# A change to a kernel

A Trainium2 kernel in Tile. Each change is traced through the code before it is run; then its result is given, and at the end why.

## The inputs

From the reference program:

~~~python
D_MODEL = 1024
BATCH = 1
SEQ = 2048
DEPTH = 1
DEC_BATCH = 8
DEC_SEQ = 1
PAST_LEN = 16384
PAGE_SIZE = 128
A_WIDTH = D_MODEL
A_GROUPS = 8
A_GROUP_DIM = A_WIDTH // A_GROUPS
A_CHUNK = 128
B_HEADS = 8
B_HEAD_DIM = D_MODEL // B_HEADS
B_KEY = B_HEADS * B_HEAD_DIM
B_VAL = B_HEADS * B_HEAD_DIM
CONV_W = 4
CONV_DIM = 2 * B_KEY + B_VAL
B_CHUNK = 64
IN_SIZES = (A_WIDTH, A_WIDTH, A_WIDTH, CONV_DIM, B_VAL, B_HEADS, B_HEADS, D_MODEL, D_MODEL)
IN_DIM = 3 * A_WIDTH + CONV_DIM + B_VAL + 2 * B_HEADS + 2 * D_MODEL
EPS = 1e-6
kernel_name = "hybrid_gmlp_gated_deltanet_decode_step"
_first_inputs = setup_inputs
_narrow_inputs = setup_inputs
~~~

The reference program's inputs, by name, type and shape:

~~~text
x_prompt: float32 [1, 2048, 1024]
x_sample: float32 [8, 1, 1024]
state_gdn: float32 [1, 8, 8, 128, 128]
state_conv: float32 [1, 8, 3, 3072]
pre_norm: float32 [1, 1024]
w_in: float32 [1, 1024, 9232]
gmlp_norm: float32 [1, 1024]
w_spatial: float32 [1, 8, 128, 128]
b_spatial: float32 [1, 8, 128]
conv_w: float32 [1, 4, 3072]
a_log: float32 [1, 8]
dt_bias: float32 [1, 8]
gdn_norm: float32 [1, 128]
w_proj_a: float32 [1, 1024, 1024]
w_proj_b: float32 [1, 1024, 1024]
w_out: float32 [1, 1024, 1024]
post_norm: float32 [1, 1024]
~~~

## The kernel

This version passes the check below. Parts that the changes do not touch are left out, as marked.

~~~python
from collections import deque
from contextlib import ExitStack
import concourse.bass as bass
from concourse import mybir
F32 = mybir.dt.float32
F32R = mybir.dt.float32r
I32 = mybir.dt.int32
AF = mybir.ActivationFunctionType
ALU = mybir.AluOpType
AX = mybir.AxisListType
PSUM = bass.MemoryType.PSUM
DRAM = bass.MemoryType.DRAM
P = 128
KB = 8
NH = 8
NS = 8
EPS = 1e-6
HALF = 1024
WT = [1024, 1032]
TB3 = [(0, 344), (344, 344), (688, 336)]
TBS = [[(0, 512), (512, 512)], [(0, 344), (344, 344), (688, 344)]]
STRIDE = 2850
PIN = True
def hybrid_step(tc, d):
    nc = tc.nc
    if PIN:
        mm = lambda *a, **k: tc.keep_in_program_order(nc.tensor.matmul(*a, **k))
        transpose = lambda *a, **k: tc.keep_in_program_order(nc.tensor.transpose(*a, **k))
    else:
        mm, transpose = nc.tensor.matmul, nc.tensor.transpose
    top = ExitStack()
    cp = top.enter_context(tc.tile_pool(name="cp", bufs=1))
    ap = top.enter_context(tc.tile_pool(name="apool", bufs=1))
    wp = top.enter_context(tc.tile_pool(name="wp", bufs=2))
    tp = top.enter_context(tc.tile_pool(name="tp", bufs=3))
    dp = top.enter_context(tc.tile_pool(name="dp", bufs=1, space=DRAM))
    pa = top.enter_context(tc.tile_pool(name="pa", bufs=3, space=PSUM))
    dma = nc.sync.dma_start
    def big():
        return tp.tile([P, 3, 344], F32, tag="big", name="big", bufs=4)
    flat = lambda t: t.rearrange("p a b -> p (a b)")
    cst = cp.tile([P, 4 * P + 48], F32, name="cst")
    dma(cst, d["cst"])
    ident = cst[:, 0:P]
    uinc = cst[:, P:2 * P]
    ustr = cst[:, 2 * P:3 * P]
    ones = uinc[:, P - 1:P].to_broadcast([P, P])
    maskadd = cst[:, 3 * P:4 * P]
    fold = cst[0:32, 4 * P:4 * P + 16]
    idc = cst[:, 4 * P + 16:4 * P + 48]
    vecs = cp.tile([P, 17], F32, name="vecs")
    dma(vecs, d["vecs"])
    preg = vecs[:, 0:8]
    gmlpg = vecs[:, 8:16]
    gdng = vecs[:, 16:17]
    hb = cp.tile([P, 32], F32, name="hb")
    dma(hb, d["hvec"].partition_broadcast(P))
    dtb = hb[:, 8:16]
    ws00 = hb[:, 16:24]
    bs0 = hb[:, 24:32]
    convw = cp.tile([P, 24, 4], F32, name="convw")
    dma(convw, d["convw"])
    nea = cp.tile([P, 8], F32, name="nea")
    S = cp.tile([P, NH, P], F32, name="S")
    nc.gpsimd.memset(S, 0.0)
    hist = cp.tile([P, 24, 3], F32, name="hist")
    nc.gpsimd.memset(hist, 0.0)
    rx = cp.tile([P, 17], F32, name="rx")
    ssx = cp.tile([P, 17], F32, name="ssx")
    nc.gpsimd.memset(ssx[:, 16:17], 1.0)
    qs = cp.tile([P, 24, NS], F32, name="qs")
    zbs = cp.tile([P, NH, NS], F32, name="zbs")
    abs_d = dp.tile([NS, 16], F32, name="abs_d")
    nwt = cp.tile([P, 64], F32, name="nwt")
    m_sp = [[dp.tile([P, WT[f]], F32, name=f"m{f}_{g}") for g in range(8)] for f in range(2)]
    ya_sp = [dp.tile([8, P, WT[f]], F32, name=f"ya{f}") for f in range(2)]
    yb_sp = [dp.tile([8, P, WT[f]], F32, name=f"yb{f}") for f in range(2)]
    g_sp = [[[dp.tile([P, WT[f]], F32, name=f"g{f}_{s}_{j}") for j in range(8)] for s in range(2)] for f in range(2)]
    t1_sp = [[dp.tile([P, WT[f]], F32, name=f"t1{f}_{j}") for j in range(8)] for f in range(2)]
    mg_sp = [dp.tile([8, P, WT[f]], F32, name=f"mg{f}") for f in range(2)]
    gc_sp = [dp.tile([64, P], F32, name=f"gc{f}") for f in range(2)]
    def rsqrt(y, x, n, pp=P):
        t = nwt[:pp, :n]
        nc.vector.tensor_scalar(t.bitcast(I32), x.bitcast(I32), 1, None, ALU.logical_shift_right)
        nc.vector.tensor_scalar(y.bitcast(I32), t.bitcast(I32), -1, 0x5F3759DF, ALU.mult, ALU.add)
        for _ in range(3):
            nc.vector.tensor_tensor(t, y, y, ALU.mult)
            nc.vector.scalar_tensor_tensor(t, t, -0.5, x, ALU.mult, ALU.mult)
            nc.vector.scalar_tensor_tensor(y, t, 1.5, y, ALU.add, ALU.mult)
    bgq, chq, smq, cvq = deque(), deque(), deque(), deque()
    ended = set()
    def advance(q):
        while q:
            try:
                next(q[0])
                return True
            except StopIteration:
                q.popleft()
        return False
    def step():
        a = advance(chq)
        b = advance(smq)
        c = advance(cvq)
        return advance(bgq) or a or b or c
    def drain():
        while step():
            pass
    class Job:
        def __init__(self, w, acts, tbs, evac, pre=None, mid=None, m=P):
            self.w, self.acts, self.tbs, self.evac, self.pre, self.mid, self.m = w, acts, tbs, evac, pre, mid, m
            self.raw = self.hi = self.lo = self.ahead = None
        def last(self, b):
            return b == len(self.tbs) - 1
    def load(j):
        if j.raw is None:
            j.raw = wp.tile([P, KB, P], F32, tag="raw", name="raw", bufs=1)
            dma(j.raw[:, :, :j.m], j.w)
    def split(j):
        if j.hi is None:
            load(j)
            j.hi = wp.tile([P, KB, P], F32R, tag="hi", name="hi")
            j.lo = wp.tile([P, KB, P], F32R, tag="lo", name="lo")
            m = j.m
            nc.scalar.activation(j.hi[:, :, :m], j.raw[:, :, :m], AF.Copy)
            nc.vector.tensor_tensor(j.lo[:, :, :m], j.raw[:, :, :m], j.hi[:, :, :m].bitcast(F32), ALU.subtract)
    streamed = [0]
    def products(j, b):
        off, w = j.tbs[b]
        ah, al = j.acts
        ps = pa.tile([P, 512], F32, tag="acc", name="acc")
        out = ps[:j.m, :w]
        i = 0
        for k in range(KB):
            for wt, at in ((j.hi, ah), (j.hi, al), (j.lo, ah)):
                nc.tensor.matmul(out, wt[:, k, :j.m], at[:, k, off:off + w], start=(i == 0), stop=(i == 23))
                i += 1
                streamed[0] += w
# ... lines 138 to 141 left out
        if j.mid:
            j.mid(b)
    def run(groups):
        jobs = [j for g in groups for j in g]
        pos = 0
        for g in groups:
            for j in g:
                split(j)
                if j.pre:
                    j.pre()
            last = g[-1]
            nxt = jobs[pos + len(g): pos + len(g) + 2]
            for b in range(len(last.tbs)):
                if g[0].ahead:
                    g[0].ahead(b)
                for j in g:
                    if b == 0 and nxt:
                        load(nxt[0])
                    if len(g) == 1:
                        if b == 1 and nxt:
                            split(nxt[0])
                    elif j is last and j.last(b) and nxt:
                        split(nxt[0])
                    products(j, b)
            pos += len(g)
    def wblk(i):
        return d["w_blk"][i]
    def new_set(pool, pre):
        return [pool.tile([P, KB, 1032], F32R, name=pre + n) for n in "hl"]
    def split_into(at, k, src, off, w):
        nc.scalar.activation(at[0][:, k, off:off + w], src, AF.Copy)
        nc.vector.tensor_tensor(at[1][:, k, off:off + w], src, at[0][:, k, off:off + w].bitcast(F32), ALU.subtract)
    def pieces(w):
        n = 1032 // w
        return [(k0, min(n, KB - k0)) for k0 in range(0, KB, n)]
    def piece(n, w):
        return flat(big())[:, :n * w].rearrange("p (k t) -> p k t", t=w)
    def build_h(f, off, w, at):
        pr = pa.tile([P, 512], F32, tag="acc", name="pr")
        a = 0
        while a < w:
            tt = off + a
            ti, r = divmod(tt, P)
            if f and tt >= HALF:
                n = NS
                col, r, pp = rx[0:NS, 16:17], 0, NS
            else:
                n = min(P - r, w - a, (HALF - tt))
                col, pp = rx[:, f * 8 + ti:f * 8 + ti + 1], P
            nc.tensor.matmul(pr[:, a:a + n], col.to_broadcast([pp, P]), ident[:pp, r:r + n], start=True, stop=True)
            a += n
        for k0, n in pieces(w):
            t = piece(n, w)
            dma(t, d[f"xT{f}"][k0:k0 + n, :, off:off + w].rearrange("k p t -> p k t"))
            for k in range(k0, k0 + n):
                tk = t[:, k - k0, :]
                nc.vector.scalar_tensor_tensor(tk, tk, preg[:, k:k + 1], pr[:, :w], ALU.mult, ALU.mult)
                split_into(at, k, tk, off, w)
    def src3(sp_):
        return lambda k, n, off, w: sp_[k:k + n, :, off:off + w].rearrange("k p t -> p k t")
    def build_y(src, off, w, at):
        for k0, n in pieces(w):
            t = piece(n, w)
            dma(t, src(k0, n, off, w))
            for k in range(k0, k0 + n):
                split_into(at, k, t[:, k - k0, :], off, w)
                yield
    def x_stats(i0, i1, pool, tag, bufs):
        for i in range(i0, i1):
            xt = pool.tile([P, 1024], F32, tag=tag, name="xt", bufs=bufs)
            if i < 16:
                dma(xt, d["x_tok"][i * P:(i + 1) * P, :])
                nc.scalar.activation(xt, xt, AF.Square, accum_out=ssx[:, i:i + 1])
            else:
                dma(xt[0:NS], d["x_smp"])
                nc.scalar.activation(xt[0:NS], xt[0:NS], AF.Square, accum_out=ssx[0:NS, 16:17])
            yield
        n = i1 - i0
        nc.vector.tensor_scalar(ssx[:, i0:i1], ssx[:, i0:i1], 1.0 / 1024, EPS, ALU.mult, ALU.add)
        rsqrt(rx[:, i0:i1], ssx[:, i0:i1], n)
        yield
    main = ExitStack()
    sp = main.enter_context(tc.tile_pool(name="sp", bufs=1, reuse_waits="tile"))
    pg = main.enter_context(tc.tile_pool(name="pg", bufs=1, space=PSUM))
    def btile(tag, dt=F32, shape=(P, 8, P)):
        return sp.tile(list(shape), dt, tag=tag, name=tag, bufs=2 if tag == "AT" else 1)
    BT = ["E", "G", "M", "AT", "Y", "NV"]
    abraw = cp.tile([P, KB, 16], F32, name="abraw")
    dma(abraw, d["w_ab"])
    abw = cp.tile([P, KB, 32], F32R, name="abw")
    nc.scalar.activation(abw[:, :, 0:16], abraw, AF.Copy)
    nc.vector.tensor_tensor(abw[:, :, 16:32], abraw, abw[:, :, 0:16].bitcast(F32), ALU.subtract)
    nc.scalar.activation(nea, hb[:, 0:8], AF.Exp)
    nc.vector.tensor_scalar(nea, nea, -1.0, None, ALU.mult)
    class ABJob:
        pass
    hc = [{}, {}]
    def ab_products(off, w, at, ab_sb):
        ps = pa.tile([P, 512], F32, tag="acc", name="acc")
        for k in range(KB):
            for i, t in enumerate(at):
                nc.tensor.matmul(ps[0:32, :w], abw[:, k, :], t[:, k, off:off + w], start=(k == 0 and i == 0), stop=(k == KB - 1 and i == 1))
        nc.scalar.activation(ab_sb[:, off:off + w], ps[0:32, :w], AF.Copy)
    def decays(f, ab_sb):
        def hct(n):
            t = sp.tile([P, 64], F32, tag=n, name=n, bufs=2)
            hc[f][n] = t
            return t
        pc = pg.tile([P, 512], F32, tag="tr", name="pc")
        for n in range(8):
            mm(pc[:, n * 16:(n + 1) * 16], ab_sb[:, n * P:(n + 1) * P], fold, start=True, stop=True)
        if f:
            mm(pc[0:NS, 128:144], ab_sb[:, HALF:HALF + NS], fold, start=True, stop=True)
            st = sp.tile([NS, 16], F32, tag="st", name="st")
            nc.vector.tensor_copy(st, pc[0:NS, 128:144])
# ... lines 257 to 259 left out
        beta, g = hct("beta"), hct("g")
        v3 = lambda t: t.rearrange("p (n h) -> p n h", h=8)
        nc.vector.tensor_tensor(v3(g), pv[:, :, 0:8], dtb.unsqueeze(1).to_broadcast([P, 8, 8]), ALU.add)
        nc.scalar.activation(v3(beta), pv[:, :, 8:16], AF.Exp, scale=-1.0)
        softplus_sigmoid(g, beta, nea.unsqueeze(1).to_broadcast([P, 8, 8]), v3)
        yield
        pc = pg.tile([P, 512], F32, tag="tr", name="pc")
        mm(pc[:, 0:64], uinc, g, start=True, stop=True)
        mm(pc[:, 64:128], ustr, g, start=True, stop=True)
        gcol, neg, edl = hct("gcol"), hct("neg"), hct("edl")
        nc.vector.tensor_copy(gcol, pc[:, 0:64])
        nc.scalar.activation(neg, pc[:, 0:64], AF.Exp)
        nc.scalar.activation(edl, pc[:, 64:128], AF.Exp)
        nc.vector.tensor_scalar(neg, neg, -1.0, None, ALU.mult)
        yield
        pc = pg.tile([P, 512], F32, tag="tr", name="pc")
        transpose(pc[0:64, 0:P], gcol, ident)
        gr = sp.tile([64, P], F32, tag="gr", name="gr")
# ... lines 278 to 280 left out
    def softplus_sigmoid(g, beta, neab, v3):
        pp, w = g.shape[0], g.shape[1]
        s = sp.tile([P, 64], F32, tag="sg0", name="sg0")[:pp, :w]
        s2 = sp.tile([P, 64], F32, tag="sg1", name="sg1")[:pp, :w]
        p = sp.tile([P, 64], F32, tag="sg2", name="sg2")[:pp, :w]
        e = sp.tile([P, 64], F32, tag="sg3", name="sg3")[:pp, :w]
        nc.vector.tensor_scalar(beta, beta, 1.0, None, ALU.add)
        nc.vector.reciprocal(beta, beta)
        nc.vector.scalar_tensor_tensor(s, g, -1.0, g, ALU.mult, ALU.min)
        nc.scalar.activation(e, s, AF.Exp)
        nc.vector.tensor_scalar(s, e, 2.0, None, ALU.add)
        nc.vector.reciprocal(s, s)
        nc.vector.tensor_tensor(s, s, e, ALU.mult)
        nc.vector.tensor_tensor(s2, s, s, ALU.mult)
        nc.vector.tensor_scalar(p, s2, 1.0 / 15, None, ALU.mult)
        for c in (13, 11, 9, 7, 5, 3):
            nc.vector.scalar_tensor_tensor(p, p, 1.0 / c, s2, ALU.add, ALU.mult)
        nc.vector.scalar_tensor_tensor(p, p, 1.0, s, ALU.add, ALU.mult)
        nc.vector.tensor_scalar(g, g, 0.0, None, ALU.max)
        nc.vector.scalar_tensor_tensor(g, p, 2.0, g, ALU.mult, ALU.add)
        nc.vector.tensor_tensor(v3(g), v3(g), neab, ALU.mult)
    def v_rows(f, g, vT, vt, ssv):
        for gi in range(2):
            tr = pg.tile([P, 512], F32, tag="tr" if gi == 0 else "kq", name="vtr")
            for n in range(4):
                c = gi * 4 + n
                transpose(tr[:, n * P:(n + 1) * P], vT[:, c * P:(c + 1) * P], ident)
            nc.vector.tensor_copy(vt[:, gi * 4:gi * 4 + 4, :], tr.rearrange("p (n c) -> p n c", c=P))
            for n in range(4):
                c = gi * 4 + n
                junk = sp.tile([P, P], F32, tag="junk", name="junk", bufs=2)
                nc.scalar.activation(junk, tr[:, n * P:(n + 1) * P], AF.Square, accum_out=ssv[:, c * 8 + g:c * 8 + g + 1])
            yield
    def v_mix(f, vts, ssv, sv):
        xv = sp.tile([P, 8], F32, tag="xv", name="xv")
        rv = sp.tile([P, 8], F32, tag="rv", name="rv")
        nc.vector.tensor_reduce(xv, ssv.rearrange("p (n g) -> p n g", g=8), AX.X, ALU.add)
        nc.vector.tensor_scalar(xv, xv, 1.0 / 1024, EPS, ALU.mult, ALU.add)
        rsqrt(rv, xv, 8)
        yield
        if f:
            sq = sp.tile([P, 64], F32, tag="sq", name="sq")
            nc.scalar.activation(sq, sv.rearrange("p g b -> p (g b)"), AF.Square)
            pc = pg.tile([P, 512], F32, tag="tr", name="pc")
            for g in range(8):
                mm(pc[:, 0:NS], ones, sq[:, g * 8:g * 8 + 8], start=(g == 0), stop=(g == 7))
            xs = sp.tile([P, NS], F32, tag="xs", name="xs")
            rs = sp.tile([P, NS], F32, tag="rs", name="rs")
            nc.vector.tensor_scalar(xs, pc[:, 0:NS], 1.0 / 1024, EPS, ALU.mult, ALU.add)
            rsqrt(rs, xs, NS)
            nc.vector.tensor_tensor(sv, sv, rs.unsqueeze(1).to_broadcast([P, 8, NS]), ALU.mult)
            nc.vector.tensor_tensor(sv, sv, gmlpg.unsqueeze(2).to_broadcast([P, 8, NS]), ALU.mult)
            dma(d["o_vr"], sv)
            ms = sp.tile([P, 8, NS], F32, tag="ms", name="ms")
            nc.vector.tensor_tensor(ms, sv, ws00.unsqueeze(2).to_broadcast([P, 8, NS]), ALU.mult)
            nc.vector.tensor_tensor(ms, ms, bs0.unsqueeze(2).to_broadcast([P, 8, NS]), ALU.add)
            for g in range(8):
                dma(m_sp[f][g][:, HALF:HALF + NS], ms[:, g, :])
            yield
        for g in range(8):
            wst = sp.tile([P, P], F32, tag="r", name="wst", bufs=2)
            dma(wst, d["ws"][g])
            nc.gpsimd.affine_select(wst, wst, [[1, P]], ALU.is_ge, 0.0, base=0, channel_multiplier=-1)
            bb = sp.tile([P, P], F32, tag="w", name="bb", bufs=2)
            dma(bb, d["bs"][g:g + 1, :].partition_broadcast(P))
            nc.gpsimd.tensor_tensor(vts[g], vts[g], rv.unsqueeze(2).to_broadcast([P, 8, P]), ALU.mult)
            for _ in range(4 if g == 0 else 1):
                yield
            for gi in range(2):
                mx = pg.tile([P, 512], F32, tag="o" if gi == 0 else "kq", name="mx")
                for n in range(4):
                    mm(mx[:, n * P:(n + 1) * P], vts[g][:, gi * 4 + n, :], wst, start=True, stop=True)
                mo = sp.tile([P, 512], F32, tag="yT", name="mo", bufs=2)
                nc.vector.scalar_tensor_tensor(mo.rearrange("p (n t) -> p n t", t=P), mx.rearrange("p (n t) -> p n t", t=P), gmlpg[:, g:g + 1],
                                               bb.unsqueeze(1).to_broadcast([P, 4, P]), ALU.mult, ALU.add)
                dma(m_sp[f][g][:, gi * 512:(gi + 1) * 512], mo)
                yield
    def head(f, h, T):
        hcf = hc[f]
        col = lambda n, c: hcf[n][:, c * 8 + h:c * 8 + h + 1]
        kq = T["kq"]
        kT, qT = kq[:, 0, :], kq[:, 1, :]
        tk = lambda c: slice(c * P, (c + 1) * P)
        small = lambda n, bufs=1: sp.tile([P, 8], F32, tag="s_" + n, name="s_" + n, bufs=bufs)
        G, E = btile("G"), btile("E")
        dma(G, gc_sp[f].rearrange("(n h) t -> h n t", h=8)[h].partition_broadcast(P))
        ssk, ssq, so = small("ssk"), small("ssq"), small("so", 2)
        KD = sp.tile([P, 8, P], F32, tag="KD", name="KD", bufs=2)
        def turned(src, tag, gi):
            tr = pg.tile([P, 512], F32, tag=tag, name="trn")
            for n in range(4):
                transpose(tr[:, tk(n)], src[:, tk(gi * 4 + n)], ident)
            return tr
        def squares(tr, gi, acc):
            for n in range(4):
                c = gi * 4 + n
                junk = sp.tile([P, P], F32, tag="junk", name="junk", bufs=2)
                nc.scalar.activation(junk, tr[:, tk(n)], AF.Square, accum_out=acc[:, c:c + 1])
        for _ in range(0):
            yield
        yield
        for gi in range(2):
            tr = turned(kT, "tr", gi)
            squares(tr, gi, ssk)
            for n in range(4):
                c = gi * 4 + n
                nc.vector.tensor_scalar(KD[:, c, :], tr[:, tk(n)], col("edl", c), None, ALU.mult)
            yield
            squares(turned(qT, "kq", gi), gi, ssq)
            for c in range(gi * 4, gi * 4 + 4):
                tc.keep_in_program_order(nc.vector.scalar_tensor_tensor(E[:, c, :], G[:, c, :], col("gcol", c), maskadd, ALU.subtract, ALU.add))
            yield
        nk, bb, fe, rk, eg = small("nk"), small("bb", 2), small("fe", 2), small("rk"), small("eg", 2)
        nc.scalar.activation(E, E, AF.Exp)
        nc.scalar.activation(G, G, AF.Exp)
        nc.scalar.activation(eg, G[:, :, P - 1], AF.Copy)
        nc.vector.tensor_scalar(ssk, ssk, EPS, None, ALU.add)
        nc.vector.tensor_scalar(fe, ssq, EPS, EPS * P, ALU.add, ALU.mult)
        nc.vector.reciprocal(bb, ssk)
# ... lines 400 to 404 left out
        M, AT = btile("M"), btile("AT")
        parts = []
        def parted(c):
            kh = sp.tile([P, 2, P], F32R, tag="kh", name="kh", bufs=2)
            kl = sp.tile([P, 2, P], F32R, tag="kl", name="kl", bufs=2)
            nc.scalar.activation(kh, kq[:, :, tk(c)], AF.Copy)
            nc.gpsimd.tensor_tensor(kl, kq[:, :, tk(c)], kh.bitcast(F32), ALU.subtract)
            parts.append((kh, kl))
        parted(0)
        yield
        for c in range(8):
# ... lines 416 to 418 left out
            pk = pg.tile([P, 2, P], F32, tag="kq" if c % 2 else "tr", name="pk")
# ... lines 420 to 429 left out
        Yc = btile("Yc", shape=(P, 8, 32))
# ... lines 431 to 436 left out
        for l in range(31):
            bc = sp.tile([P, 8, 32], F32, tag="bc", name="bc", bufs=2)
# ... lines 439 to 448 left out
        Y = btile("Y")
        nc.gpsimd.memset(Y, 0.0)
        X2 = sp.tile([P, 8, 64], F32, tag="yT", name="X2", bufs=2)
        X, g2s = X2[0:64], X2
        nc.gpsimd.memset(X, 0.0)
        NV = btile("NV")
# ... lines 455 to 467 left out
        g1 = pg.tile([P, 8, 32], F32, tag="kq", name="g1")
# ... lines 469 to 475 left out
        p2 = pg.tile([P, 8, 32], F32, tag="kq", name="p2")
# ... lines 477 to 481 left out
        yt = sp.tile([32, 8, 32], F32, tag="Uc", name="yt")
# ... lines 483 to 487 left out
        g2 = pg.tile([P, 8, 64], F32, tag="kq", name="g2")
# ... lines 489 to 493 left out
        p3 = pg.tile([P, 8, 64], F32, tag="kq", name="p3")
# ... lines 495 to 499 left out
    def chain(f, h, kT, qT, KD, NV, AT, Y, zb, bb, fe, eg, so):
# ... lines 501 to 503 left out
        for gi in range(2):
            O = pg.tile([P, 4, P], F32, tag="o", name="O")
            for n in range(4):
                c = gi * 4 + n
                t = slice(c * P, (c + 1) * P)
                p1 = pg.tile([P, P], F32, tag="ch", name="p1", bufs=2)
                mm(p1, kT[:, t], Sh, start=True, stop=True)
                r = sp.tile([P, P], F32, tag="r", name="r", bufs=2)
                nc.vector.scalar_tensor_tensor(r, p1, col("neg", c), NV[:, c, :], ALU.mult, ALU.add)
                yield
                pz = pg.tile([P, P], F32, tag="ch", name="pz", bufs=2)
                mm(pz, Y[:, c, :], r, start=True, stop=True)
                mm(O[:, n, :], qT[:, t], Sh, start=True, stop=False)
                w = sp.tile([P, P], F32, tag="w", name="w", bufs=2)
                nc.scalar.activation(w, pz, AF.Copy, scale=bb[:, c:c + 1])
                yield
                pu = pg.tile([P, P], F32, tag="ch", name="pu", bufs=2)
# ... lines 521 to 524 left out
            OS = sp.tile([P, 4, P], F32, tag="OS", name="OS")
            rk = sp.tile([P, 4], F32, tag="s_rko", name="rko")
            cs = slice(gi * 4, gi * 4 + 4)
            for n in range(4):
                c = gi * 4 + n
                junk = sp.tile([P, P], F32, tag="junk", name="junk", bufs=2)
# ... lines 531 to 537 left out
            tr = pg.tile([P, 512], F32, tag="tr", name="otr")
            for n in range(4):
                transpose(tr[:, n * P:(n + 1) * P], OS[:, n, :], ident)
            yT = sp.tile([P, 512], F32, tag="yT", name="yT", bufs=2)
# ... lines 542 to 547 left out
    def conv_job(f, kind, h, acts, T, after=None):
        blk = kind * 8 + h
        st = {}
        def pre():
            if kind == 2:
                T["v"] = sp.tile([P, 1032], F32, tag="vT", name="vT")[:, 0:HALF]
            if kind == 1:
                T["kq"] = sp.tile([P, 2, HALF], F32, tag="kq", name="kq", bufs=2)
            st["raw"] = sp.tile([P, 3 + 1032], F32, tag="craw", name="craw", bufs=2)
            nc.gpsimd.tensor_copy(st["raw"][:, 0:3], hist[:, blk, :])
        def evac(b, ps, off, w):
            raw = st["raw"]
            nc.scalar.activation(raw[:, 3 + off:3 + off + w], ps[:, :w], AF.Copy)
            if not job.last(b):
                return
            nc.gpsimd.tensor_copy(hist[:, blk, :], raw[:, HALF:HALF + 3])
            if f:
                nc.gpsimd.tensor_copy(qs[:, blk, :], raw[:, HALF + 3:HALF + 3 + NS])
            cvq.append(conv(raw))
# ... lines 567 to 581 left out
    def zb_job(f, h, acts, T):
        def pre():
            T["zb"] = sp.tile([P, 1032], F32, tag="zb", name="zb", bufs=1)
        def evac(b, ps, off, w):
            zb = T["zb"]
            nc.scalar.activation(zb[:, off:off + w], ps[:, :w], AF.Silu)
            if b == 2 and f:
                nc.gpsimd.tensor_copy(zbs[:, h, :], zb[:, HALF:HALF + NS])
        return Job(wblk(48 + h), acts, TBS[f], evac, pre)
    def zu_jobs(f, g, acts):
        st = {}
        def pre():
            st["m"] = flat(big())
            dma(st["m"][:, :WT[f]], m_sp[f][g])
        def ez(b, ps, off, w):
            t = tp.tile([P, 512], F32, tag="t", name="t", bufs=2)
            nc.scalar.activation(t[:, :w], ps[:, :w], AF.Silu)
            m = st["m"][:, off:off + w]
            nc.gpsimd.tensor_tensor(m, m, t[:, :w], ALU.mult)
        def eu(b, ps, off, w):
            m = st["m"][:, off:off + w]
            nc.vector.tensor_tensor(m, ps[:, :w], m, ALU.mult)
            if job.last(b):
                dma(ya_sp[f][g], st["m"][:, :WT[f]])
        job = Job(wblk(g), acts, TBS[f], eu)
        return Job(wblk(16 + g), acts, TBS[f], ez, pre), job
    def gate_job(f, s, j, acts):
        st = {}
        def evac(b, ps, off, w):
            if b == 0:
                st["g"] = flat(big())
            nc.scalar.activation(st["g"][:, off:off + w], ps[:, :w], AF.Copy)
            if job.last(b):
                dma(g_sp[f][s][j], st["g"][:, :WT[f]])
        job = Job(wblk(56 + 8 * s + j), acts, TBS[f], evac)
        return job
    def v_job(f, g, acts, hs):
        st = {}
        def pre():
            st["v"] = sp.tile([P, 3 + 1032], F32, tag="craw", name="vT", bufs=2)
        def evac(b, ps, off, w):
            v = st["v"]
            nc.scalar.activation(v[:, off:off + w], ps[:, :w], AF.Copy)
            if job.last(b):
                if f:
                    nc.gpsimd.tensor_copy(hs["sv"][:, g, :], v[:, HALF:HALF + NS])
                bgq.append(v_rows(f, g, v, hs["vts"][g], hs["ssv"]))
        job = Job(wblk(8 + g), acts, TBS[f], evac, pre)
        return job
    def samples():
        while "E" not in ended:
            yield
        first = flat(btile("E"))
# ... lines 635 to 639 left out
        dma(d["o_cs"][:, :, 2, :], qs)
        cb = lambda i: convw[:, :, i:i + 1].to_broadcast([P, 24, NS])
        nc.vector.tensor_tensor(acc, xe[:, :, 0, :], cb(0), ALU.mult)
        for i in range(1, 4):
            nc.vector.tensor_tensor(t, xe[:, :, i, :] if i < 3 else qs, cb(i), ALU.mult)
            nc.vector.tensor_tensor(acc, acc, t, ALU.add)
        nc.scalar.activation(acc, acc, AF.Silu)
        yield
        pool = flat(btile("G"))
        used = [0]
        def cut(n):
            used[0] += n
            return pool[:, used[0] - n:used[0]]
        ab = cut(128).rearrange("p (b c) -> p b c", c=16)
        dma(ab, abs_d.partition_broadcast(P))
        g = cut(64)
        be = cut(64)
        hb3 = lambda x: x.rearrange("p (h b) -> p h b", b=NS)
        nc.vector.tensor_tensor(hb3(g), ab[:, :, 0:8].rearrange("p b h -> p h b"), dtb.unsqueeze(2).to_broadcast([P, 8, NS]), ALU.add)
        nc.scalar.activation(hb3(be), ab[:, :, 8:16].rearrange("p b h -> p h b"), AF.Exp, scale=-1.0)
        softplus_sigmoid(g, be, nea.unsqueeze(2).to_broadcast([P, 8, NS]), hb3)
        nc.scalar.activation(g, g, AF.Exp)
        yield
        sq = cut(128)
        qk = acc[:, 0:16, :].rearrange("p h b -> p (h b)")
        nc.scalar.activation(sq, qk, AF.Square)
        pc = pg.tile([P, 512], F32, tag="tr", name="pc")
        mm(pc[:, 0:128], ones, sq, start=True, stop=True)
        xs = cut(128)
        rs = pool[:, 0:128]
        nc.vector.tensor_scalar(xs, pc[:, 0:128], EPS, None, ALU.add)
        for i in range(2):
            rsqrt(rs[:, i * 64:i * 64 + 64], xs[:, i * 64:i * 64 + 64], 64)
        nc.vector.tensor_scalar(rs[:, 0:64], rs[:, 0:64], float(P) ** -0.5, None, ALU.mult)
        kqp = cut(128).rearrange("p (x two) -> p x two", two=2)
        nc.vector.tensor_tensor(kqp[:, :, 1], qk[:, 0:64], rs[:, 0:64], ALU.mult)
# ... lines 676 to 678 left out
        pd = pg.tile([P, 512], F32, tag="kq", name="pd")
        mm(pd[:, 0:64], ones, sq[:, 0:64], start=True, stop=True)
        kqd = cut(64)
        nc.vector.tensor_copy(kqd, pd[:, 0:64])
        yield
        while (1, NH - 2) not in ended:
            yield
        uv = cut(128).rearrange("p (x two) -> p x two", two=2)
        for h in range(NH):
            Ss = sp.tile([P, NS, P], F32, tag="craw", name="Ss", bufs=2)
# ... lines 689 to 691 left out
            pu = pg.tile([P, 512], F32, tag="tr", name="pu")
            for b in range(NS):
                i = h * NS + b
                mm(pu[:, 2 * b:2 * b + 2], Ss[:, b, :], kqp[:, i, :], start=True, stop=True)
            nc.vector.tensor_copy(uv[:, h * NS:(h + 1) * NS, :], pu[:, 0:16].rearrange("p (x two) -> p x two", two=2))
            yield
# ... lines 698 to 700 left out
        nc.vector.tensor_tensor(de, uv[:, :, 0], g, ALU.mult)
        nc.vector.tensor_tensor(de, vv, de, ALU.subtract)
        nc.vector.tensor_tensor(de, de, be, ALU.mult)
        nc.vector.tensor_tensor(o, uv[:, :, 1], g, ALU.mult)
        nc.vector.tensor_tensor(kqd, kqd, de, ALU.mult)
        nc.vector.tensor_tensor(o, o, kqd, ALU.add)
        pt = pg.tile([P, 512], F32, tag="tr", name="pt")
        transpose(pt[0:64, 0:P], de, ident)
        dr = sp.tile([64, P], F32, tag="gr", name="dr")
        nc.vector.tensor_copy(dr, pt[0:64, 0:P])
        de_d = dp.tile([64, P], F32, name="de_d")
# ... lines 712 to 714 left out
        po = pg.tile([P, 512], F32, tag="kq", name="po")
        mm(po[:, 0:64], ones, sq[:, 0:64], start=True, stop=True)
        nc.vector.tensor_scalar(xs[:, 0:64], po[:, 0:64], 1.0 / P, EPS, ALU.mult, ALU.add)
        rsqrt(rs[:, 0:64], xs[:, 0:64], 64)
# ... lines 719 to 723 left out
        dbs = sp.tile([P, 2, HALF], F32, tag="kq", name="dbs", bufs=2)
        def fetch(h):
            Ss = sp.tile([P, NS, P], F32, tag="craw", name="Ss", bufs=2)
            dma(Ss, d["st_gdn"][h])
            db = dbs[:, h % 2, :].rearrange("p (b v) -> p b v", v=P)
            dma(db, de_d[h * NS:(h + 1) * NS, :].partition_broadcast(P))
            return Ss, db
        nxt = fetch(0)
        for _ in range(3):
            yield
        for h in range(NH):
            Ss, db = nxt
            hs = slice(h * NS, (h + 1) * NS)
            nc.gpsimd.tensor_tensor(Ss, Ss, g[:, hs].unsqueeze(2).to_broadcast([P, NS, P]), ALU.mult)
            yield
            if h < NH - 1:
                nxt = fetch(h + 1)
            yield
            for b in range(NS):
# ... lines 743 to 748 left out
    A = new_set(ap, "A")
    B = [None, None]
    def before(job, go):
        p0 = job.pre
        def pre():
            go()
            if p0:
                p0()
        job.pre = pre
    def half(f):
        st = {"vts": []}
        def first():
            st["ab"] = flat(big())[0:32]
            st["ssv"] = sp.tile([P, 64], F32, tag="ssv", name="ssv")
            st["sv"] = sp.tile([P, 8, NS], F32, tag="sv", name="sv") if f else None
        def vt_tile(g):
            if g < 6:
                return btile(BT[g])
            if g == 6:
                return sp.tile([P, 8, P], F32, tag="KD", name="vt6", bufs=2)
            return sp.tile([P, 1032], F32, tag="zb", name="vt7", bufs=1)[:, 0:HALF].rearrange("p (n c) -> p n c", c=P)
        vj = [v_job(f, g, A, st) for g in range(8)]
        for g in range(8):
            before(vj[g], lambda g=g: st["vts"].append(vt_tile(g)))
        before(vj[0], first)
        def ab_first(b):
            ab_products(*vj[0].tbs[b], A, st["ab"])
            if vj[0].last(b):
                bgq.append(decays(f, st["ab"]))
        vj[0].mid = ab_first
        groups = [[vj[0], vj[1]]] + [[j] for j in vj[2:]]
        free = []
        for g in range(8):
            free += list(zu_jobs(f, g, A))
            free += [gate_job(f, 0, g, A), gate_job(f, 1, g, A)]
        def mix():
            bgq.append(v_mix(f, st["vts"], st["ssv"], st["sv"]))
            if f == 0:
                smq.append(x_stats(8, 17, sp, "vT", 1))
        late_zb = []
        for h in range(NH):
            T = {}
            def after(h=h, T=T):
                bgq.append(head(f, h, T))
                if f and h == NH - 1:
                    smq.append(samples())
            js = [conv_job(f, 1, h, A, T), conv_job(f, 0, h, A, T, after), conv_job(f, 2, h, A, T)]
            js[2:2] = late_zb
            late_zb = [zb_job(f, h, A, T)]
            if h == 0:
                before(js[0], mix)
            js += free[h * 3:h * 3 + 3]
            if h == NH - 1:
                js += late_zb + free[24:]
            groups += [[j] for j in js]
        def turn(b):
            if f == 0:
                build_h(1, *TBS[1][b], A)
            else:
                for _ in build_y(src3(ya_sp[0]), *TB3[b], A):
                    pass
        if f == 0:
            for j in groups[0] + groups[-1]:
                j.tbs = TB3
        groups[-1][-1].mid = turn
        return groups
    all_groups = half(0) + half(1)
    g0 = all_groups[0]
    for _ in x_stats(0, 3, sp, "kq", 2):
        pass
    load(g0[0])
    build_h(0, *TB3[0], A)
    for j in g0:
        split(j)
    rest = x_stats(3, 8, sp, "kq", 2)
    def ahead(b):
        if b == 0:
            for _ in rest:
                pass
        else:
            build_h(0, *TB3[b], A)
    g0[0].ahead = ahead
    def gate_tiles(f, s, j):
        g = late_pools["e"].tile([P, 1032], F32, tag="g", name="g", bufs=2)
        dma(g[:, :WT[f]], g_sp[f][s][j])
        return g
    def pa_job(f, j, acts):
        st = {}
        def pre():
            st["g"] = gate_tiles(f, 0, j) if "e" in late_pools else sp.tile([P, 1032], F32, tag="craw", name="g", bufs=2)
            if "e" not in late_pools:
                dma(st["g"][:, :WT[f]], g_sp[f][0][j])
        def evac(b, ps, off, w):
            t = st["g"][:, off:off + w]
            nc.scalar.activation(t, t, AF.Sigmoid)
            nc.vector.tensor_tensor(t, t, ps[:, :w], ALU.mult)
            if job.last(b):
                dma(t1_sp[f][j], st["g"][:, :WT[f]])
        job = Job(d["w_pa"][j], acts, TBS[f], evac, pre)
        return job
    def pb_job(f, j, acts):
        st = {}
        def pre():
            st["g"] = gate_tiles(f, 1, j)
            st["u"] = late_pools["e"].tile([P, 1032], F32, tag="u", name="u", bufs=2)
            dma(st["u"][:, :WT[f]], t1_sp[f][j])
        def evac(b, ps, off, w):
            t, u = st["g"][:, off:off + w], st["u"][:, off:off + w]
            nc.scalar.activation(t, t, AF.Sigmoid)
            nc.vector.tensor_tensor(t, t, ps[:, :w], ALU.mult)
            nc.gpsimd.tensor_tensor(t, t, u, ALU.add)
            if job.last(b):
                dma(mg_sp[f][j], st["g"][:, :WT[f]])
        job = Job(d["w_pb"][j], acts, TBS[f], evac, pre)
        return job
    late = ExitStack()
    late_pools = {}
    def refill(at, src, f):
        def go():
            drain()
            for off, w in TBS[f]:
                bgq.append(build_y(src, off, w, at))
        return go
    def open_late():
        drain()
        main.close()
        B[:] = new_set(late.enter_context(tc.tile_pool(name="bp", bufs=1, reuse_waits="tile")), "B")
        late_pools["e"] = late.enter_context(tc.tile_pool(name="ep", bufs=2, reuse_waits="tile"))
    ra = refill(B, src3(yb_sp[0]), 0)
    def first_b():
        open_late()
        dma(d["o_cp"], hist)
        ra()
    def out_job(f, i, acts):
        m = P if i < 8 else NS
        st = {}
        def pre():
            if "o" not in late_pools:
                drain()
                late_pools["o"] = late_pools["e"]
                late_pools["postg"] = late_pools["o"].tile([P, 1024], F32, name="postg", bufs=1)
                dma(late_pools["postg"], d["postg"].partition_broadcast(P))
            pgb = late_pools["o"]
            st["x"] = pgb.tile([P, 1032], F32, tag="g", name="x", bufs=2)[:, 0:1024]
            r0 = f * HALF + i * P
            dma(st["x"][:m], d["x_tok"][r0:r0 + P, :] if i < 8 else d["x_smp"])
            st["o"] = pgb.tile([P, 1032], F32, tag="u", name="ob", bufs=2)[:, 0:1024]
            st["ss"] = pgb.tile([P, 4], F32, tag="ss", name="ss", bufs=2)
        def evac(b, ps, off, w):
            o, ss, x = st["o"], st["ss"], st["x"]
            pgb, postg = late_pools["o"], late_pools["postg"]
            junk = pgb.tile([P, 512], F32, tag="jk", name="jk", bufs=2)
            nc.scalar.activation(junk[:m, :w], ps[:m, :w], AF.Square, accum_out=ss[:m, b:b + 1])
            nc.vector.tensor_tensor(o[:m, off:off + w], ps[:m, :w], postg[:m, off:off + w], ALU.mult)
            if job.last(b):
                tot = pgb.tile([P, 2], F32, tag="tot", name="tot", bufs=2)
# ... lines 905 to 908 left out
                r0 = f * HALF + i * P
                dma(d["o_y"][r0:r0 + P, :] if i < 8 else d["o_ys"], o[:m])
        job = Job(mg_sp[f][:, :, i * P:i * P + m].rearrange("j p t -> p j t"), acts, TBS[0], evac, pre, m=m)
        return job
    def chained(js, k, go):
        before(js[k], go)
        return js
    tail = chained([pa_job(0, j, A) for j in range(8)], 2, first_b)
    tail[0].tbs = TB3
    tail += chained([pb_job(0, j, B) for j in range(8)], 0, refill(A, src3(ya_sp[1]), 1))
    tail += chained([pa_job(1, j, A) for j in range(8)], 0, refill(B, src3(yb_sp[1]), 1))
    tail += chained([pb_job(1, j, B) for j in range(8)], 0,
                    refill(A, lambda k, n, off, w: d["w_out"][:, k:k + n, off:off + w], 0))
    tail += [out_job(f, i, A) for f in range(2) for i in range(8 + f)]
    run(all_groups + [[j] for j in tail])
    late.close()
    top.close()
_OUTS = {
# ... lines 927 to 929 left out
def kernel(**inputs):
# ... lines 931 to 937 left out
    c = np.ascontiguousarray
    t3 = lambda m: m.T.reshape(8, 128, -1)
    w = a["w_in"][0]
    blocks = lambda m: m.reshape(8, 128, -1, 128).transpose(2, 1, 0, 3)
    w72 = np.concatenate([w[:, :7168], w[:, 7184:]], axis=1)
    idx = np.arange(128)
# ... lines 944 to 946 left out
    cst = np.concatenate([
        np.eye(128, dtype=f4), (idx[:, None] <= idx[None, :]).astype(f4), (idx[:, None] > idx[None, :]).astype(f4),
        np.where(idx[:, None] <= idx[None, :], f4(0), f4(-1e30)).astype(f4),
        fold, np.tile(np.eye(32, dtype=f4), (4, 1)),
    ], axis=1)
    arr = {
        "xT0": t3(x[:1024]), "xT1": t3(np.concatenate([x[1024:], xs], axis=0)),
        "x_tok": x, "x_smp": xs,
        "w_blk": blocks(w72), "w_ab": w[:, 7168:7184].reshape(8, 128, 16).transpose(1, 0, 2),
        "w_pa": blocks(a["w_proj_a"][0]), "w_pb": blocks(a["w_proj_b"][0]),
        "w_out": a["w_out"][0].reshape(8, 128, 1024).transpose(1, 0, 2),
        "vecs": np.concatenate([a["pre_norm"][0].reshape(8, 128).T, a["gmlp_norm"][0].reshape(8, 128).T, a["gdn_norm"][0].reshape(1, 128).T], axis=1),
        "hvec": np.concatenate([a["a_log"][0], a["dt_bias"][0], a["w_spatial"][0][:, 0, 0], a["b_spatial"][0][:, 0]]),
        "convw": a["conv_w"][0].reshape(4, 24, 128).transpose(2, 1, 0),
        "ws": a["w_spatial"][0].transpose(0, 2, 1), "bs": a["b_spatial"][0],
        "st_conv": a["state_conv"][0].reshape(8, 3, 24, 128).transpose(3, 2, 1, 0),
        "st_gdn": a["state_gdn"][0].transpose(1, 2, 0, 3),
        "postg": a["post_norm"][0], "cst": cst,
    }
    nc = bacc.Bacc("TRN2", target_bir_lowering=False, num_devices=1)
    d = {}
    for k in arr:
        arr[k] = c(arr[k])
        d[k] = nc.dram_tensor("in_" + k, arr[k].shape, mybir.dt.from_np(arr[k].dtype), kind="ExternalInput").ap()
    for k, s in _OUTS.items():
        d[k] = nc.dram_tensor("out_" + k, s, F32, kind="ExternalOutput").ap()
# ... lines 973 to 985 left out
~~~

## The check

Each version is built for the chip and then run in the instruction-level simulator with its race detector on. The run must end, and the outputs must be finite and agree with the reference within bounds. A version can fail by a data race, a semaphore race, a deadlock, NaN or inf, wrong values, a read of memory that it has not written, or a refusal by the build. The simulator fills memory that was never written with NaN and refuses most reads of bytes that still belong to an earlier tile. Tile gives a tile its slot at its first write; tiles of one tag take their slots in the order in which the code first writes them, while other ready work may be reordered; a deadlock over slots is found when the kernel is built.

## Change 1, to the kernel above

~~~diff
--- before.py
+++ after.py
@@ -17,6 +17,7 @@
 EPS = 1e-6
 HALF = 1024
 WT = [1024, 1032]
+TBV = [(0, 256), (256, 384), (640, 384)]
 TB3 = [(0, 344), (344, 344), (688, 336)]
 TBS = [[(0, 512), (512, 512)], [(0, 344), (344, 344), (688, 344)]]
 STRIDE = 2850
@@ -40,7 +41,6 @@
         return tp.tile([P, 3, 344], F32, tag="big", name="big", bufs=4)
     flat = lambda t: t.rearrange("p a b -> p (a b)")
     cst = cp.tile([P, 4 * P + 48], F32, name="cst")
-    dma(cst, d["cst"])
     ident = cst[:, 0:P]
     uinc = cst[:, P:2 * P]
     ustr = cst[:, 2 * P:3 * P]
@@ -49,17 +49,14 @@
     fold = cst[0:32, 4 * P:4 * P + 16]
     idc = cst[:, 4 * P + 16:4 * P + 48]
     vecs = cp.tile([P, 17], F32, name="vecs")
-    dma(vecs, d["vecs"])
     preg = vecs[:, 0:8]
     gmlpg = vecs[:, 8:16]
     gdng = vecs[:, 16:17]
     hb = cp.tile([P, 32], F32, name="hb")
-    dma(hb, d["hvec"].partition_broadcast(P))
     dtb = hb[:, 8:16]
     ws00 = hb[:, 16:24]
     bs0 = hb[:, 24:32]
     convw = cp.tile([P, 24, 4], F32, name="convw")
-    dma(convw, d["convw"])
     nea = cp.tile([P, 8], F32, name="nea")
     S = cp.tile([P, NH, P], F32, name="S")
     nc.gpsimd.memset(S, 0.0)
@@ -168,15 +165,23 @@
         return d["w_blk"][i]
     def new_set(pool, pre):
         return [pool.tile([P, KB, 1032], F32R, name=pre + n) for n in "hl"]
-    def split_into(at, k, src, off, w):
+    def split_into(at, k, src, off, w, eng=nc.vector):
         nc.scalar.activation(at[0][:, k, off:off + w], src, AF.Copy)
-        nc.vector.tensor_tensor(at[1][:, k, off:off + w], src, at[0][:, k, off:off + w].bitcast(F32), ALU.subtract)
+        eng.tensor_tensor(at[1][:, k, off:off + w], src, at[0][:, k, off:off + w].bitcast(F32), ALU.subtract)
     def pieces(w):
         n = 1032 // w
         return [(k0, min(n, KB - k0)) for k0 in range(0, KB, n)]
     def piece(n, w):
         return flat(big())[:, :n * w].rearrange("p (k t) -> p k t", t=w)
-    def build_h(f, off, w, at):
+    def build_h(f, off, w, at, start=False):
+        todo = deque(pieces(w))
+        def fetch():
+            k0, n = todo.popleft()
+            t = piece(n, w)
+            dma(t, d[f"xT{f}"][k0:k0 + n, :, off:off + w].rearrange("k p t -> p k t"))
+            return k0, n, t
+        got = deque(fetch() for _ in range(2))
+        yield
         pr = pa.tile([P, 512], F32, tag="acc", name="pr")
         a = 0
         while a < w:
@@ -190,13 +195,17 @@
                 col, pp = rx[:, f * 8 + ti:f * 8 + ti + 1], P
             nc.tensor.matmul(pr[:, a:a + n], col.to_broadcast([pp, P]), ident[:pp, r:r + n], start=True, stop=True)
             a += n
-        for k0, n in pieces(w):
-            t = piece(n, w)
-            dma(t, d[f"xT{f}"][k0:k0 + n, :, off:off + w].rearrange("k p t -> p k t"))
+        while got:
+            k0, n, t = got.popleft()
             for k in range(k0, k0 + n):
                 tk = t[:, k - k0, :]
                 nc.vector.scalar_tensor_tensor(tk, tk, preg[:, k:k + 1], pr[:, :w], ALU.mult, ALU.mult)
-                split_into(at, k, tk, off, w)
+                split_into(at, k, tk, off, w, nc.gpsimd if start and k % 2 else nc.vector)
+            if todo:
+                got.append(fetch())
+    def run_all(gen):
+        for _ in gen:
+            pass
     def src3(sp_):
         return lambda k, n, off, w: sp_[k:k + n, :, off:off + w].rearrange("k p t -> p k t")
     def build_y(src, off, w, at):
@@ -206,9 +215,9 @@
             for k in range(k0, k0 + n):
                 split_into(at, k, t[:, k - k0, :], off, w)
                 yield
-    def x_stats(i0, i1, pool, tag, bufs):
+    def x_stats(i0, i1, tile):
         for i in range(i0, i1):
-            xt = pool.tile([P, 1024], F32, tag=tag, name="xt", bufs=bufs)
+            xt = tile(i)
             if i < 16:
                 dma(xt, d["x_tok"][i * P:(i + 1) * P, :])
                 nc.scalar.activation(xt, xt, AF.Square, accum_out=ssx[:, i:i + 1])
@@ -227,14 +236,7 @@
         return sp.tile(list(shape), dt, tag=tag, name=tag, bufs=2 if tag == "AT" else 1)
     BT = ["E", "G", "M", "AT", "Y", "NV"]
     abraw = cp.tile([P, KB, 16], F32, name="abraw")
-    dma(abraw, d["w_ab"])
     abw = cp.tile([P, KB, 32], F32R, name="abw")
-    nc.scalar.activation(abw[:, :, 0:16], abraw, AF.Copy)
-    nc.vector.tensor_tensor(abw[:, :, 16:32], abraw, abw[:, :, 0:16].bitcast(F32), ALU.subtract)
-    nc.scalar.activation(nea, hb[:, 0:8], AF.Exp)
-    nc.vector.tensor_scalar(nea, nea, -1.0, None, ALU.mult)
-    class ABJob:
-        pass
     hc = [{}, {}]
     def ab_products(off, w, at, ab_sb):
         ps = pa.tile([P, 512], F32, tag="acc", name="acc")
@@ -784,7 +786,7 @@
         def mix():
             bgq.append(v_mix(f, st["vts"], st["ssv"], st["sv"]))
             if f == 0:
-                smq.append(x_stats(8, 17, sp, "vT", 1))
+                smq.append(x_stats(8, 17, lambda i: sp.tile([P, 1032], F32, tag="vT", name="xt")[:, 0:1024]))
         late_zb = []
         for h in range(NH):
             T = {}
@@ -803,30 +805,50 @@
             groups += [[j] for j in js]
         def turn(b):
             if f == 0:
-                build_h(1, *TBS[1][b], A)
+                run_all(build_h(1, *TBS[1][b], A))
             else:
                 for _ in build_y(src3(ya_sp[0]), *TB3[b], A):
                     pass
         if f == 0:
-            for j in groups[0] + groups[-1]:
-                j.tbs = TB3
+            for j in groups[0]:
+                j.tbs = TBV
+            groups[-1][-1].tbs = TB3
         groups[-1][-1].mid = turn
         return groups
     all_groups = half(0) + half(1)
     g0 = all_groups[0]
-    for _ in x_stats(0, 3, sp, "kq", 2):
-        pass
+    def x_tile(i):
+        tag, bufs = [("kq", 2), ("kq", 2), ("M", 1), ("Y", 1), ("NV", 1), ("AT", 2), ("kq", 2), ("kq", 2)][i]
+        return sp.tile([P, 1024], F32, tag=tag, name="xt", bufs=bufs)
+    stats = [x_stats(0, 2, x_tile), x_stats(2, 5, x_tile), x_stats(5, 8, x_tile)]
+    blocks = [build_h(0, *t, A, True) for t in TBV]
+    next(stats[0])
+    next(stats[0])
+    dma(cst, d["cst"])
+    dma(vecs, d["vecs"])
+    next(blocks[0])
     load(g0[0])
-    build_h(0, *TB3[0], A)
-    for j in g0:
-        split(j)
-    rest = x_stats(3, 8, sp, "kq", 2)
+    next(stats[0])
+    run_all(blocks[0])
+    split(g0[0])
+    dma(abraw, d["w_ab"])
+    nc.scalar.activation(abw[:, :, 0:16], abraw, AF.Copy)
+    nc.vector.tensor_tensor(abw[:, :, 16:32], abraw, abw[:, :, 0:16].bitcast(F32), ALU.subtract)
+    run_all(stats[1])
+    split(g0[1])
     def ahead(b):
-        if b == 0:
-            for _ in rest:
-                pass
-        else:
-            build_h(0, *TB3[b], A)
+        if b == 1:
+            next(blocks[1])
+            for _ in range(3):
+                next(stats[2])
+            run_all(blocks[1])
+            run_all(stats[2])
+        if b == 2:
+            run_all(blocks[2])
+            dma(hb, d["hvec"].partition_broadcast(P))
+            dma(convw, d["convw"])
+            nc.scalar.activation(nea, hb[:, 0:8], AF.Exp)
+            nc.vector.tensor_scalar(nea, nea, -1.0, None, ALU.mult)
     g0[0].ahead = ahead
     def gate_tiles(f, s, j):
         g = late_pools["e"].tile([P, 1032], F32, tag="g", name="g", bufs=2)
~~~

### Trace

**1. The hunks in order.**
- `TBV = [(0,256),(256,384),(640,384)]` is a new column split.
- The DMAs of `cst`, `vecs`, `hb` and `convw` leave the top of the function.
- `split_into` takes an engine. `build_h` becomes a generator that fetches two pieces (tag `big`, 4 slots), yields, and then makes `pr` (PSUM tag `acc`) and the splits. Odd `k` go to GpSimd when `start` is set. `run_all` is new.
- `x_stats` takes a tile function.
- The load and split of `abraw`, the `nea` computation and `ABJob` are removed from their place.
- The later statistics use a [P,1032] `vT` tile, sliced to 1024.
- `turn` uses `run_all`. Group 0 of half 0 gets `TBV`, and the last job keeps `TB3`.
- The opening is rewritten: statistics 0-1, 2-4 and 5-7 on tags `kq`, `M`, `Y`, `NV` and `AT`, with the moved loads in between.

**2. Does `TBV` cover the columns and fit its buffers?** 0+256=256, 256+384=640 and 640+384=1024. The widest block is 384, below the 512 columns of `pa.tile([P, 512]...)`. The evacuation `v[:, off:off + w]` reaches column 1024 of 1035, and `ab_sb[:, off:off + w]` reaches 1024 of 1032. `last(b)` is still b=2. The streamed total is 1024 per product, as with `TB3` (344+344+336). This closes.

**3. Pieces of each width.**
- w=256: n=1032//256=4, pieces (0,4),(4,4), 1024 elements of 1032.
- w=384: n=2, pieces (0,2),(2,2),(4,2),(6,2), 768 elements.
- w=344: n=3, pieces (0,3),(3,3),(6,2), 1032 elements.

`fetch() for _ in range(2)` could hit an empty deque if a width had one piece, but each width has at least two. At w=384 the loop pops (0,2), fetches (4,2), pops (2,2), fetches (6,2), pops (4,2), then pops (6,2). All eight `k` are built once.

**4. Are the `rx` columns ready?** `next(stats[0])` twice issues the loads and squares of i=0 and 1. The third `next` runs `tensor_scalar` and `rsqrt(rx[:, 0:2])`. Block 0 reads tt=0 and 128, so `rx` columns 0 and 1. Block 1 starts at 256 and reads columns 2, 3 and 4, written by `run_all(stats[1])` before `run`. Block 2 starts at 640=5·128 and reads 5, 6 and 7. In `ahead(1)` three `next` calls issue the squares, and `run_all(stats[2])` then computes the roots before `ahead(2)`. Block 1 does not touch those columns, so its place ahead of that root is harmless.

**5. Generator state.** Could a suspended generator lose work? `stats[0]` stops after its final yield with nothing left to do. `blocks[0]` and `blocks[1]` are advanced once and then exhausted by `run_all`. `blocks[2]` is exhausted in one go. `turn` wraps the call in `run_all`, so no `build_h` is created and left unrun.

**6. Who writes the moved constants before their readers?**
- `cst` and `vecs`: loaded before `next(blocks[0])`. `ident` and `preg` are first read in `run_all(blocks[0])`, and the statistics read neither.
- `abraw`, `abw`: the DMA, then the copy to columns 0:16, then the subtraction to 16:32. The first reader is `ab_products`, through `mid(0)` inside `run`.
- `hb`, `nea`, `convw`: written in `ahead(2)`. `decays` reads `dtb` and `nea`, but is queued only at `if vj[0].last(b)`, after the b=2 product and so after `ahead(2)`. `v_rows` is queued at the last evacuation and reads none of them. `v_mix` is queued before `js[0]` of head 0, later still; `conv` comes from conv jobs, later too.

Part of `products` is left out. On the printed lines every queue is empty until the b=2 evacuation, so stepping earlier would find nothing.

**7. GpSimd operands.** The new `tensor_tensor` reads `tk` (SBUF, tag `big`) and `at[0]` viewed as F32 (SBUF), and writes `at[1]` (SBUF, F32R). The PSUM operand `pr` stays in `nc.vector.scalar_tensor_tensor`. The Trainium skill's PSUM page bars GpSimd from PSUM, and none is touched. `parted` already has the same form, an F32R output of a GpSimd subtraction. VectorE writes `tk`, and ScalarE writes `at[0]`; these are tracked tile accesses, so cross-engine waits are generated. The release of a `big` piece depends on all accessors, including GpSimd. All operands start at partition 0, so the differing-quadrant hazard does not arise.

**8. Can `big` run out?** `ab` is created in `first` and first written by `ab_products` at b=0, after both pieces of block 0 are consumed. In `ahead(1)` at most two pieces are live, since a new fetch follows the use of the popped one: 2+1=3 of 4. `ahead(2)` is the same. At the end of half 0, `turn` runs beside the last gate tile `g`: 2+1=3 again. The last `zu` tile's store was issued before it. A fetch that needs an old slot waits for earlier-written work only, so no cycle forms on the sync queue.

**9. Reused `sp` tags.** x tiles 0 and 1 take `kq`; 2, 3, 4 and 5 take `M`, `Y`, `NV` and `AT`; 6 and 7 take `kq` again. Each has 1024·4=4096 bytes, equal to a `btile` and half of a `kq` slot, and the `bufs` values match (1, with `AT` and `kq` 2). Is one still held when a v tile wants it? `vt_tile` makes the `M` tile in `vj[2]`'s pre and `AT`, `Y` and `NV` later, while the x tiles end at their square, issued by `ahead(1)`. Tiles 6 and 7 wait on tiles 0 and 1, finished long before. No cycle; tag sizes do not grow. The `vT` tile of 1032 matches the `conv_job` tile, and its slice [0:NS] stays legal.

**10. Weight slots.** `raw` has one slot. `split(g0[0])` consumes it, and `split(g0[1])` then loads and consumes it. `hi` and `lo` have two slots, filled by these two jobs. The third split comes at `j is last and j.last(b)`, after `products(vj[0], 2)` in code, so its slot is released by earlier work. `load(nxt[0])` at b=0 follows both splits.

**11. Writes to `A` beside products.** `ahead(1)` writes columns 256:640 while b=0 products read 0:256, which is disjoint. In `turn`, block b of `TBS[1]` is (0,344), (344,344), (688,344), and the last job's `TB3` blocks start at the same offsets. Each is rebuilt only after that block's product has been written in code, so later reads of the job do not meet new data. Giving `TB3` only to `groups[-1][-1]` loses nothing, since that group has one job.

**12. Weighing.** The riskiest new accesses are the late reads of `nea` and `hb`, closed by `bgq.append(decays(...))` standing under `last(b)` after `ahead(2)`, and the prefetch in `big`, closed by the count of three live tiles in four slots. The arithmetic of each element is unchanged. No fault was found on the printed lines, so the forecast is a pass, with some doubt left for the omitted part of `products`.

Verdict before the run: it passes the check (chance of passing: 90 in 100).

### Result

The version passed the check.

## Why change 1 passed

A near version deadlocked:

~~~text
DeadlockException: Deadlock detected!
Tile Yc_2882 (needed by I-2887, InstTensorCopy from kernel.py::436) is waiting for a slot of tag 'Yc' (without tag= or offset=, a tile's tag is its name) of pool 'sp' (bufs=1); all of that tag's slots are held by Yc_1967.
Tile hi_546 (needed by I-548, InstActivation from kernel.py::121) is waiting for a slot of tag 'hi' (without tag= or offset=, a tile's tag is its name) of pool 'wp' (bufs=2); all of that tag's slots are held by hi_223, hi_253.
Tile xt_339 (needed by I-340, InstDMACopy from kernel.py::222) is waiting for a slot of tag 'craw' of pool 'sp' (bufs=2); all of that tag's slots are held by vT_260, vT_262.
[cut]
~~~

From that version to this one:

~~~diff
--- before.py
+++ after.py
@@ -819,5 +819,5 @@
     g0 = all_groups[0]
     def x_tile(i):
-        tag, bufs = [("kq", 2), ("kq", 2), ("M", 1), ("Y", 1), ("NV", 1), ("craw", 2), ("kq", 2), ("kq", 2)][i]
+        tag, bufs = [("kq", 2), ("kq", 2), ("M", 1), ("Y", 1), ("NV", 1), ("AT", 2), ("kq", 2), ("kq", 2)][i]
         return sp.tile([P, 1024], F32, tag=tag, name="xt", bufs=bufs)
     stats = [x_stats(0, 2, x_tile), x_stats(2, 5, x_tile), x_stats(5, 8, x_tile)]
~~~

The most fragile place is the slot for statistics tile 5, which `ahead(1)` squares in the middle of group 0. In this version `x_tile(5)` takes tag `AT` (2 slots). The v tile on `AT` comes only in `vj[3]`'s pre, so a slot is free.

The near version differs only in `("craw", 2)` at that index. `v_job` keeps its raw rows under `craw`. `vj[0]` and `vj[1]` share group 0, and their b=0 evacuations first write two such tiles before `ahead(1)`. The message shows this: `xt_339` waits for `craw`, held by `vT_260` and `vT_262`.

Those tiles are freed only by `v_rows`, queued under `if job.last(b)`, after b=2 products. Block 2 of `TBV` starts at column 640 and reads `rx` columns 5 to 7. `run_all(stats[2])` computes these from squares that include tile 5. The cycle closes. `hi_546`, waiting on `hi_223` and `hi_253`, is likely a consequence: the two group jobs cannot finish b=2.

The rule, a tag's slot is held until the tile's last access and is taken at first write, comes from the stated check and the message. The build finds the cycle, so no program reaches a chip.

The trace in hindsight. Step 9 decided it: it maps tiles 2 to 5 onto `M`, `Y`, `NV` and `AT`, and sees that `vt_tile` asks for `M` from `vj[2]` on and the others later, after the squares issued by `ahead(1)`. Recounted, a tile has 4096 bytes, like a `btile`, and the `bufs` agree.

Step 12 ranks `nea`, `hb` and `big` as riskiest and passes over this slot choice, the one the near version broke.

Steps 6, 8, 10 and 11 lean partly on `products`, whose middle lines are left out. The pass settles the doubt about queues stepping early, and about a deadlock over the slots of `big`, which the build would have refused; it settles nothing about a chip.

To carry over. When scratch tiles borrow a tag inside a group of jobs, check whether that group's own tiles already hold every slot of the tag, and whether their release depends on the value the scratch tile computes.
